# A change to a kernel

A Trainium2 kernel in raw Bass. Each change is traced through the code before it is run; then its result is given, and at the end why.

## The inputs

From the reference program:

~~~python
D_MODEL = 1024
BATCH = 1
SEQ = 512
DEPTH = 2
CHUNK = 64
D_HEAD = 64
QBLOCK = 128
ROPE_THETA = 10000.0
EPS = 1e-6
A_HEADS = 4
A_DV = 2 * D_HEAD
B_HEADS = 8
B_LOOKBACK = 8
B_BAND = (B_LOOKBACK + 1) * CHUNK
B_MAX_REL = 256
B_REL_SIZE = CHUNK + B_MAX_REL
C_HEADS = 4
C_DV = 2 * D_HEAD
N_BRANCH = 3
D_FF = 2816
A_QK = A_HEADS * 2 * D_HEAD
A_V = A_HEADS * A_DV
B_QKV = B_HEADS * D_HEAD
C_QK = C_HEADS * D_HEAD
C_V = C_HEADS * C_DV
SPLITS = (A_QK, A_QK, A_V, B_QKV, B_QKV, B_QKV, C_QK, C_QK, C_V, C_V, N_BRANCH * D_MODEL)
IN_COLS = sum(SPLITS)
DEPTH_2 = 1
ATT_HEADS = 8
ATT_HEAD_DIM = 64
ATT_WIDTH = ATT_HEADS * ATT_HEAD_DIM
ATT_PATTERNS = ((128, 1), (512, 4), (2048, 16))
ATT_BLOCK = 128
SSD_HEADS = 8
SSD_HEAD_DIM = 64
SSD_WIDTH = SSD_HEADS * SSD_HEAD_DIM
SSD_GROUPS = 2
SSD_STATE = 128
SSD_CHUNK = 128
SSD_CONV_CH = SSD_WIDTH + 2 * SSD_GROUPS * SSD_STATE
DT_MIN = 0.001
DT_MAX = 0.1
LRU_WIDTH = 512
LRU_BLOCKS = 8
LRU_C = 8.0
CONV_WIDTH = 4
def setup_inputs(seed=0):
    out = dict(first_inputs(seed))
    for name, value in second_inputs(seed + 1).items():
        if name != "x":
            out[name + "_2"] = value
    return out
def setup_inputs(seed=0):
    import zlib
    import numpy as np
    out = dict(_drawn_inputs(seed))
    spreads = {}
    factors = {'ffn1_norm': 3.103,
     'a_q_norm': 4.287,
     'a_k_norm': 4.213,
     'a_lambda_q1': 3.581,
     'a_subln': 9.904,
     'b_q_norm': 8.0,
     'b_k_norm': 8.0,
     'c_out_norm': 5.909,
     'ffn2_norm': 4.622,
     'ssd_conv_b_2': 17.988,
     'ssd_d_2': 37.432,
     'ssd_norm_2': 23.272,
     'lru_ba_2': 200.0,
     'lru_bx_2': 200.0,
     'a_lambda_q2': 3.668,
     'b_rel_bias': 2.902,
     'norm_mix_2': 5.355,
     'ssd_dt_bias_2': 4.889,
     'ssd_a_log_2': 5.742,
     'lru_conv_w_2': 26.016,
     'lru_conv_b_2': 64.0,
     'lru_wa_2': 64.0,
     'lru_wx_2': 41.296,
     'lru_lambda_2': 64.0,
     'norm_ffn_2': 8.0}
    for name, (base, spread) in spreads.items():
        noise = np.random.default_rng([zlib.crc32(name.encode()), seed]).standard_normal(out[name].shape)
        drawn = base * np.exp(spread * noise) if base else spread * noise
        out[name] = __import__('jax').numpy.asarray(drawn.astype(out[name].dtype))
    for name, factor in factors.items():
        out[name] = (out[name] * factor).astype(out[name].dtype)
    return out
~~~

## The kernel

This version passes the check below. Parts that the changes do not touch are left out, as marked.

~~~python
import math
from dataclasses import dataclass, field
import numpy as np
import concourse.bass as bass
from concourse import mybir
from concourse.alu_op_type import AluOpType as ALU
F32 = mybir.dt.float32
F32R = mybir.dt.float32r
ACT = mybir.ActivationFunctionType
P = 128
T = 512
D = 1024
KD = 8
KB = 1024
NEG = -1.0e30
# ... lines 16 to 29 left out
    at, out = 0, {}
# ... lines 31 to 40 left out
VEC, NVEC = vec_layout()
# ... lines 42 to 46 left out
class Steps:
    def __init__(self, nc, name, by=1):
        self.sem, self.by, self.n, self.at, self.counted = nc.alloc_semaphore(name), by, 0, {}, False
    def up(self, *keys):
        self.n += self.by
        for k in keys:
            if self.counted:
                assert self.at[k] == self.n, k
            else:
                assert k not in self.at, k
                self.at[k] = self.n
        return self.sem, self.by
    def sig(self, *keys):
        return self.sem, max(self.at[k] for k in keys) if self.counted else 0
    def total(self):
        return self.sem, max(self.at.values()) if self.counted else 0
# ... lines 63 to 65 left out
    def then_inc(self, sem, by):
        return self
    def wait_ge(self, sem, value):
        return self
# ... lines 70 to 76 left out
        self.engine, self.past = engine, {}
        self.dma_start = engine.dma_start
    def wait_ge(self, sem, value):
        if value > self.past.get(id(sem), 0):
            self.past[id(sem)] = value
            self.engine.wait_ge(sem, value)
# ... lines 83 to 161 left out
    def chunk(self, at, ticks, kt, n, loads, src, pre=(), post=(), gone=(), ext=False):
# ... lines 163 to 165 left out
        before = [self.mix(*x) for x in pre]
# ... lines 167 to 186 left out
    def fill(self, key, at, banks, chunks, need=None):
# ... lines 188 to 216 left out
        cs, at = [], self.now
# ... lines 218 to 221 left out
        banks = [2 * self.side, 2 * self.side + 1, 2 - 2 * self.side, 3 - 2 * self.side]
# ... lines 223 to 248 left out
def plan_ffn(p, st, keep):
    _, _, wd, l, _ = FFN[st]
    at = {}
# ... lines 252 to 258 left out
        at[0, name] = p.now
        p.fill((st, 0, name), p.now, banks, pieces(0, name, 8), need)
    def product(b, name, banks, need=None):
        at[b, name] = p.now
# ... lines 263 to 277 left out
    def down(g, last):
# ... lines 279 to 281 left out
        if last:
            steps = [(kb, m) for kb in range(2) for m in (0, 2, 4)] + [(0, 6), (1, 6)]
            home = {0: (4, 5), 2: (0, 1), 4: (2, 3), 6: (4, 5)}
        else:
            steps = [(kb, q + m) for q in (0, 4) for kb in range(2) for m in (0, 2)]
# ... lines 287 to 316 left out
    at["end"] = p.now
    return at
class Kernel:
    def __init__(self, nc, dram):
        self.nc, self.d = nc, dram
        self.bank = [nc.alloc_psum_tensor(f"bank{i}", [P, T], F32)[:, :] for i in range(8)]
        self.pe, self.act, self.dve = (Steps(nc, f"s_{n}_steps") for n in ("tensor", "scalar", "vector"))
# ... lines 324 to 330 stand in the diff
        for i in range(2):
            self.steps[f"table{i}"] = Steps(nc, f"s_table{i}_landed", 16)
            self.steps[f"swap{i}"] = Steps(nc, f"s_swap{i}_landed", 16)
        self.memory()
        self.layout()
    def sig(self, ref):
        return self.steps[ref[0]].sig(ref[1])
    def sb(self, name, cols, at, dt=F32):
        return self.nc.alloc_sbuf_tensor_at(f"k_{name}", [P, cols], dt, offset=at)[:, :]
    def memory(self):
# ... lines 341 to 349 left out
        hi, lo = sb("xh", 8 * T, xo, F32R), sb("xl", 8 * T, xo + 16 * KB, F32R)
        self.XN = [(tile(hi, i), tile(lo, i)) for i in range(8)]
        at = base + 48 * KB
# ... lines 353 to 357 left out
        self.C = C = sb("const", NCONST, at)
# ... lines 359 to 364 left out
        self.vec = sb("vec", NVEC, ph + 102 * KB)
        self.lamv = sb("lamv", 512, ph + 100 * KB)
# ... lines 367 to 398 left out
        self.XC, self.TAB2 = f("xc2", 4, 82), f("tab2", 2, 90)
# ... lines 400 to 406 stand in the diff
    def x_ready(self, st, k):
        if st == 0:
            return (f"x{k}", "x")
        before = st - 1
# ... lines 411 to 413 left out
        self.at = {}
        p.open_more(-9.0, None)
        for st in range(8):
# ... lines 417 to 424 left out
    def plan_mixer(self, p, st, l):
        at = {"start": p.now}
        out = lambda eng, job: (lambda m: (eng, ("out", st, job, m)))
        turns = lambda job: (lambda m: ("act" if m % 2 == 0 else "dve", ("out", st, job, m)))
        lin = lambda job, c0, n, eng: at.update({job: p.linear((st, job), "w_in", l, 0, KD, c0, n, out(eng, job))})
# ... lines 430 to 433 left out
        for job, c0 in (("bq", 1536), ("bk", 2048)):
# ... lines 435 to 455 left out
        at["end"] = p.now
        return at
    def plan_mixer2(self, p, st):
        at = {"start": p.now}
        turns = lambda job: (lambda m: ("act" if m % 2 == 0 else "dve", ("out", st, job, m)))
        def lin(job, c0, n, eng, name="w_in_2", r0=0, kts=KD):
            at[job] = p.linear((st, job), name, 0, r0, kts, c0, n, lambda m: (eng, ("out", st, job, m)))
        lin("q", 0, 512, "dve")
        lin("k", 512, 512, "act")
        lin("dt", 3072, 128, "dve")
        at["v"] = p.tokens((st, "v"), "w_in_2", 0, 1024, turns("v"))
# ... lines 467 to 479 stand in the diff
    def three(self, e, o, x, c, wh, wl, moving, first, end, ahead, marks):
        xh, xl, kx = x
        a, b = ((wh, wl), (xh, xl)) if moving else ((xh, xl), (wh, wl))
        e.wait_ge(*self.act.sig(("wh", c.i), ("xh",) + kx))
        e.matmul(o, a[0], b[0], start=first, stop=False, skip_group_check=True)
        e.wait_ge(*self.dve.sig(("xl",) + kx))
        if len(ahead) > 1:
            e.wait_ge(*self.sig(ahead[1]))
        if moving:
            e.matmul(o, wh, xl, start=False, stop=False, skip_group_check=True)
# ... lines 490 to 502 left out
    def pe_linear(self, e, groups, x, key):
        t, tile_ = groups[0].at, 0
        for g in groups:
            nt, k0, kts = len(g.banks), 0, sum(c.kt for c in g.chunks)
            for c in g.chunks:
                wh, wl = self.parts(c)
                for m in range(nt):
                    cols = slice(m * P, (m + 1) * P)
                    for k in range(c.kt):
                        yield t
                        t += 1
                        end, last = k0 + k == kts - 1, k == c.kt - 1
# ... lines 515 to 520 left out
    def pe_tokens(self, e, g, x, key):
        t, k0 = g.at, 0
        for c in g.chunks:
            wh, wl = self.parts(c)
            for m in range(4):
                s = slice(m * P, (m + 1) * P)
                for k in range(2):
                    yield t
                    t += 1
                    end = k0 + k == KD - 1
                    xh, xl, kx = x(k0 + k)
# ... lines 532 to 558 left out
    def pe_plain(self, e, st, name, row):
        g = self.p.group[st, 0, name]
        t, w = g.at, BLOCKS[0][1]
        for h, c in enumerate(g.chunks):
            wh, wl = self.parts(c)
            for m in range(4):
                for jj in range(2):
# ... lines 566 to 568 left out
                    end = row == "2" and j == 3
# ... lines 570 to 573 left out
    def pe_down(self, e, st, part, last):
        nf = BLOCKS[2 * part][1] // P
        steps = [(kb, m) for kb in range(2) for m in (0, 2, 4)] + [(0, 6), (1, 6)]
        if not last:
            steps = [(kb, q + m) for q in (0, 4) for kb in range(2) for m in (0, 2)]
        for kb, m0 in steps:
# ... lines 580 to 583 left out
            for m in range(2):
                cols = slice(m * P, (m + 1) * P)
                for k in range(nf):
                    yield t
                    t += 1
                    end, spent = kb == 1 and k == nf - 1, m == 1 and k == nf - 1
# ... lines 590 to 593 left out
    def pe_ffn(self, e, st):
# ... lines 595 to 599 left out
        for b in range(1, NB):
# ... lines 601 to 609 left out
            yield from self.pe_block(e, st, b, "P3", "S4", False)
        yield from self.pe_down(e, st, NB // 2 - 1, True)
    def pe_main(self, e):
        un = lambda st: (lambda k: self.UN[k] + ((st, "u", k),))
        xn = lambda st: (lambda k: self.XN[k] + ((st, "n", k),))
        for st in range(8):
# ... lines 616 to 618 left out
            elif st == 6:
                yield from self.pe_linear(e, at["q"], un(st), (st, "q"))
# ... lines 621 to 627 stand in the diff
                    yield from self.pe_linear(e, at["wo", g], y, (st, "wo", g))
            else:
# ... lines 630 to 649 left out
    def sp_main(self, e):
# ... lines 651 to 653 left out
        for n, (uid, count, free, source) in enumerate(self.p.transfers):
            for k in ahead.get(n, ()):
                e.dma_start(X3[:, k:k + 1, :], x[:, k:k + 1, :]).then_inc(*self.steps[f"x{k}"].up("x"))
# ... lines 657 to 661 left out
            e.dma_start(dst, src).then_inc(*self.steps[f"raw{uid}"].up(count))
        out = self.d["out"].rearrange("(k p) n -> p k n", p=P)
        for k in range(KD):
            e.wait_ge(*self.dve.sig(("y", k)))
            e.dma_start(out[:, k, :], self.X[k]).then_inc(*self.steps["out"].up(k))
        e.wait_ge(*self.steps["out"].here())
# ... lines 668 to 709 left out
        if st not in FFN:
# ... lines 711 to 715 left out
    def act_entry(self, e, st, k):
        s = self.SC[6 + k % 2]
        e.wait_ge(*self.sig(self.x_ready(st, k)))
        if st == 0:
            e.wait_ge(*self.steps["vec"].total())
# ... lines 721 to 772 left out
    def act_ffn_sums(self, e, st, q):
# ... lines 774 to 779 left out
        for name, src, key in (("S3", s, "ss"), ("S2", s, "s2"), ("S1", self.SC[9], "sq_"), ("S4", s, "s4")):
# ... lines 781 to 787 left out
            for i, j in enumerate(two):
                e.activation(self.SX[name][j][0], half(src, i), ACT.Copy).then_inc(*self.act.up(("xh", st, name, j)))
    def dve_ffn_sums(self, e, st, q):
        t = self.ffn_sums_ticks(st, q)
        s, d, qs, two = self.SC[6 + q], self.SC[8], self.SC[9], (2 * q, 2 * q + 1)
        def rests(name, src):
            for i, j in enumerate(two):
                hi, lo = self.SX[name][j]
                e.wait_ge(*self.act.sig(("xh", st, name, j)))
                e.tensor_tensor(lo, half(src, i), hi.bitcast(F32), ALU.subtract).then_inc(*self.dve.up(("xl", st, name, j)))
# ... lines 798 to 805 left out
        for i, j in enumerate(two):
            e.wait_ge(*self.dve.sig(("xl", st, "S3", j)))
# ... lines 808 to 813 left out
        if q:
            e.wait_ge(*self.dve.sig(("xl", st, "S1", 1)))
# ... lines 816 to 821 left out
        for i, j in enumerate(two):
            e.wait_ge(*self.dve.sig(("xl", st, "S1", two[1])))
# ... lines 824 to 840 left out
    def dve_plain(self, e, st):
        for t in range(4):
            yield self.at[st][0, "B22"] + 10.3 + 2 * t
            g = self.p.group[st, 0, "B22"]
            e.wait_ge(*self.pe.sig(("done", st, 0, "B22", t)))
# ... lines 846 to 849 left out
    def turned(self, b):
        if b == 0:
            return [(self.SC[t], ("up", t)) for t in range(4)]
# ... lines 853 to 859 stand in the diff
    def pe_turns(self, e, st, b):
        for q in range(BLOCKS[b][1] // P):
# ... lines 862 to 869 left out
            elif q > 1:
                e.wait_ge(*self.dve.sig(("xl", st, "h") + self.h_key(b, q - 2)))
            elif b:
                nf = BLOCKS[b - 1][1] // P
                back = nf - 2 + q if nf % 2 == 0 else nf - 1 - q
                e.wait_ge(*self.dve.sig(("xl", st, "h") + self.h_key(b - 1, back)))
# ... lines 876 to 879 left out
    def act_turns(self, e, st, b):
        for q in range(BLOCKS[b][1] // P):
# ... lines 882 to 887 left out
            e.activation(self.H[i][0], self.bank[6 + q % 2], ACT.Copy).then_inc(*self.act.up(("xh", st, "h", part, i)))
    def dve_turns(self, e, st, b):
        for q in range(BLOCKS[b][1] // P):
# ... lines 891 to 893 left out
            e.wait_ge(*self.act.sig(("xh", st, "h", part, i)))
            e.tensor_tensor(lo, self.bank[6 + q % 2], hi.bitcast(F32), ALU.subtract).then_inc(*self.dve.up(("xl", st, "h", part, i)))
# ... lines 896 to 898 left out
        w, banks = BLOCKS[b][1], self.p.group[st, b, "P1"].banks
# ... lines 900 to 1017 left out
                e.tensor_tensor(lo, self.SC[7 + (k - 1) % 2], hi.bitcast(F32), ALU.subtract).then_inc(*self.dve.up(("xl", st, "n", k - 1)))
    def qk_tiles(self, st):
        l, at, out = st // 3, self.at[st], []
        sg = 8 * l
        gains = {"aq": self.sm2[:, sg:sg + 1], "ak": self.vc(f"ak_{l}"), "bq": self.sm2[:, sg + 1:sg + 2], "bk": self.vc(f"bk_{l}")}
        for job in ("aq", "ak", "bq", "bk"):
# ... lines 1024 to 1035 left out
        for job, m, i, t, home, bank, gain, sums, s, r, mm_ in self.qk_tiles(st):
# ... lines 1037 to 1048 left out
        for job, m, i, t, home, bank, gain, sums, s, r, mm_ in self.qk_tiles(st):
# ... lines 1050 to 1072 left out
        for job, m, i, t, home, bank, gain, sums, s, r, mm_ in self.qk_tiles(st):
# ... lines 1074 to 1089 left out
        for job in ("cq", "ck"):
# ... lines 1091 to 1094 left out
    def pool_rotate(self, e, st):
        for n, (job, m, i, t, home, s) in enumerate(self.rotations(st)):
# ... lines 1097 to 1105 left out
            for r in range(0, P, 32):
                e.dma_start(s[r:r + 32, :], home[r ^ 32:(r ^ 32) + 32, :]).then_inc(*self.steps[f"swap{i % 2}"].up(("swap", st, job, m, r)))
    def dve_rotate(self, e, st, job, m, i, home, s):
        e.wait_ge(*self.steps[f"swap{i % 2}"].sig(("swap", st, job, m, 96)))
        e.wait_ge(*self.steps["const"].total())
# ... lines 1111 to 1115 left out
        for job, m, i, t, home, s in self.rotations(st):
# ... lines 1117 to 1133 left out
    def attention(self, st, kind):
        at = self.at[st]
        if kind == "a":
            start, end = at["start"] + 82.0, at["phase2"] - 18.0
            ring = lambda i: self.SC[(i // 2) % 4] if i % 2 == 0 else self.SC[4 + (i // 2) % 3]
            q = [(self.QKA[t], self.QKA[4 + t], self.LA[t], self.LA[4 + t]) + self.QKH[t % 2] for t in range(4)]
            ready = [(("dve", ("rot", st, "aq", t)), ("dve", ("rot", st, "ak", t))) for t in range(4)]
            v = lambda h, kt: self.QKA[8 + kt][:, h * P:(h + 1) * P]
            return dict(start=start, step=(end - start) / 37.0, ring=ring, q=q, ready=ready, v=v, dv=P, vjob="av", heads=1,
                        tab=lambda h: (self.TAB[1], ("table1", (st, "mask"))))
        ring = lambda i: self.SC[2 * ((i // 2) % 3) + i % 2]
        if kind == "b":
            start, end = at["phase2"] + 3.0, at["phase3"] - 1.0
            q = [(self.QKB[t], self.QKB[4 + t], self.LB[t], self.LB[4 + t]) + self.QKH[t % 2] for t in range(4)]
            ready = [(("dve", ("qn", st, "bq", t)), ("dve", ("qn", st, "bk", t))) for t in range(4)]
# ... lines 1149 to 1155 stand in the diff
        return dict(start=start, step=(end - start) / 37.0, ring=ring, q=q, ready=ready, v=v, dv=64, vjob="v", heads=2,
                    tab=lambda h: (self.TAB2[h % 2], (f"table{h % 2}", (st, "alibi", h))))
# ... lines 1158 to 1164 stand in the diff
                e.wait_ge(*self.pe.sig(("score", st, kind, 8 * t - 10)))
            elif kind == "b":
                e.wait_ge(*self.pe.sig(("score", st, "a", 30)))
            e.activation(qh, q, ACT.Copy).then_inc(*self.act.up(("qh", st, kind, t)))
            e.activation(kh, k, ACT.Copy).then_inc(*self.act.up(("kh", st, kind, t)))
# ... lines 1170 to 1176 stand in the diff
    def scores(self, e, outs, q, k, qcols, kcols, marks):
        qh, ql = q
        kh, kl = k
        for n, (x, y) in enumerate(((qh, kh), (ql, kh), (qh, kl))):
# ... lines 1181 to 1184 left out
    def pe_attention(self, e, st, kind):
        a = self.attention(st, kind)
# ... lines 1187 to 1326 left out
            e.tensor_tensor(y[t][1], self.bank[7], y[t][0].bitcast(F32), ALU.subtract).then_inc(*self.dve.up(("xl", st, "y", i, t), ("pair", st, kind, t)))
# ... lines 1328 to 1377 left out
        e.tensor_tensor(y[1], r, y[0].bitcast(F32), ALU.subtract).then_inc(*self.dve.up(("xl", st, "y", i, m)))
# ... lines 1379 to 1405 left out
        at = (0, 4 * P, 7 * P, 9 * P)
# ... lines 1407 to 1438 left out
        at = (0, 4 * P, 7 * P, 9 * P)
# ... lines 1440 to 1479 left out
                        e.tensor_tensor(self.MLO[k], dst, self.MHI[k].bitcast(F32), ALU.subtract).then_inc(*self.dve.up(("xl", st, "merged", k)))
# ... lines 1481 to 1488 left out
        for job in ("cq", "ck"):
# ... lines 1490 to 1521 left out
    def pool_tables(self, e, st):
        yield self.at[st]["start"] + 64.5
        e.wait_ge(*self.pe.sig(("done", st, "ak", 3)))
        e.dma_start(self.TAB[1], self.d["maskA"]).then_inc(*self.steps["table1"].up((st, "mask")))
        a = self.attention(st, "b")
        for h in range(8):
# ... lines 1528 to 1533 left out
            e.dma_start(self.TAB[s], self.d["relT"][st // 3, h]).then_inc(*self.steps[f"table{s}"].up((st, "rel", h)))
        r = self.retention_ticks(st)
        for h in range(4):
# ... lines 1537 to 1539 left out
            e.dma_start(self.TAB[s], self.d["decay"][h]).then_inc(*self.steps[f"table{s}"].up((st, "decay", h)))
    def m2_drains(self, st, job, n=1):
        at = self.at[st][job]
# ... lines 1543 to 1562 left out
    def dve_m2_xc(self, e, st):
        for j in range(2):
            for m, t, bank in self.m2_drains(st, ("xc", j)):
                yield t + 0.4
                e.wait_ge(*self.pe.sig(("done", st, ("xc", j), m)))
                self.conv_taps(e, bank, self.XC[2 * j + m], "lcw", "lcb", 2 * j + m, 4, [("out", st, ("xc", j), m)])
    def act_m2_gelu(self, e, st):
        for j in range(2):
            for m, t, bank in self.m2_drains(st, ("gelu", j)):
                yield self.at[st]["gelu", j][0].at + 16.4 + 0.1 * m
                e.wait_ge(*self.pe.sig(("done", st, ("gelu", j), m)))
                self.table(e, "gelu", False)
                e.activation(self.GE[2 * j + m], bank, ACT.Gelu_apprx_tanh).then_inc(*self.act.up(("out", st, ("gelu", j), m)))
# ... lines 1576 to 1587 left out
    def dve_m2_xbc(self, e, st):
        for m, t, bank in self.m2_drains(st, "xbc"):
            yield t + 0.4
            e.wait_ge(*self.pe.sig(("done", st, "xbc", m)))
            self.conv_taps(e, bank, self.CV[m], "cw", "cb", m, 8, [("out", st, "xbc", m)])
    def act_m2_xbc(self, e, st):
        for m, t, bank in self.m2_drains(st, "xbc"):
            yield t + 4.5
            e.wait_ge(*self.dve.sig(("out", st, "xbc", m)))
# ... lines 1597 to 1605 stand in the diff
            yield t + 5.0 * i
            e.wait_ge(*self.dve.sig(("out", st, ("xc", q), 1)))
            e.wait_ge(*self.steps["wb"].total())
# ... lines 1609 to 1615 stand in the diff
    def lru_tiles(self, m):
        i = m % 2
        return self.SC[6 + 2 * i], self.SC[7 + 2 * i], (self.AV[2 * m] if m < 2 else (self.ACC, self.R)[i])
    def act_lru(self, e, st, q):
        t, banks = self.lru_ticks(st, q), self.lru_banks(st, q)
        two = (2 * q, 2 * q + 1)
        sp, nsp = self.sm3[:, 296:300], self.sm3[:, 300:304]
        for i, m in enumerate(two):
# ... lines 1624 to 1626 left out
            if q:
                e.wait_ge(*self.dve.sig(("xl", st, "y", 1, m - 2)))
# ... lines 1629 to 1649 left out
        for m in two:
            r, g, a = self.lru_tiles(m)
            yield t + 20.0 + 3 * (m % 2)
            e.wait_ge(*self.dve.sig(("lru", st, m)))
            y = self.Y2[self.y2(1, m)]
            if m == 3:
                e.wait_ge(*self.pe.sig(("score", st, "m2", 30)))
            e.activation(y[0], r, ACT.Copy).then_inc(*self.act.up(("xh", st, "y", 1, m)))
    def dve_lru(self, e, st, q):
# ... lines 1659 to 1673 left out
        for m in two:
# ... lines 1675 to 1681 left out
            e.wait_ge(*self.act.sig(("out", st, ("gelu", m // 2), m % 2)))
            e.tensor_tensor(r, r, self.GE[m], ALU.mult).then_inc(*self.dve.up(("lru", st, m)))
            yield t + 21.0 + 3 * (m % 2)
            y = self.Y2[self.y2(1, m)]
            e.wait_ge(*self.act.sig(("xh", st, "y", 1, m)))
            e.tensor_tensor(y[1], r, y[0].bitcast(F32), ALU.subtract).then_inc(*self.dve.up(("xl", st, "y", 1, m)))
# ... lines 1688 to 1730 left out
    def dve_steps(self, e, st):
# ... lines 1732 to 1742 left out
        e.tensor_tensor(b3(s["dt"]), b3(b[:, 0:32]), bc8(self.vec[:, c:c + 8]), ALU.add).then_inc(*self.dve.up(("dtb", st)))
# ... lines 1744 to 1757 left out
    def act_steps(self, e, st):
# ... lines 1759 to 1763 left out
        e.activation(self.sm3[:, 256:264], self.vec[:, c:c + 8], ACT.Exp).then_inc(*self.act.up(("av", st)))
        yield t + 27.0
        e.wait_ge(*self.dve.sig(("decraw", st)))
        if self.loaded not in ("natural_log_exp_and_others", "exp_and_others"):
            self.table(e, "exp_and_others")
        e.activation(s["dec"], s["dec"], ACT.Exp).then_inc(*self.act.up(("dec", st)))
        e.activation(self.sm3[:, 264:296], s["tot"], ACT.Exp).then_inc(*self.act.up(("cdec", st)))
    def ssd_ticks(self, st):
        x = self.at[st]["xbc"]
        t = done_tick(x[1], 1)
        u = done_tick(x[3], 1)
# ... lines 1775 to 1782 stand in the diff
    def pe_ssd_setup(self, e, st):
        t = self.ssd_ticks(st)
        for c in range(4):
            yield t["xdt", c]
            b = self.bank[4 + c]
            e.wait_ge(*self.act.sig(("ct", st, 3)))
            e.wait_ge(*self.sig((("dve", ("max", st, "m2", 30)), ("dve", ("max", st, "m2", 31)), ("act", ("pt", st, "m2", 31)),
                                 ("dve", ("pair", st, "m2", 3)))[c]))
# ... lines 1791 to 1793 left out
        for g in range(2):
            yield t["bc", g]
            e.wait_ge(*self.act.sig(("ct", st, 6 + g)))
            e.wait_ge(*self.dve.sig(("xdt", st, 2 * g + 1)))
# ... lines 1798 to 1804 left out
    def pe_ssd_state(self, e, st):
        t = self.ssd_ticks(st)
        for c in range(3):
            yield t["state", c]
            e.wait_ge(*self.dve.sig(("xdc", st, c)))
# ... lines 1810 to 1824 left out
    def dve_ssd_setup(self, e, st):
        t, s = self.ssd_ticks(st), self.ssd_steps()
        r3 = lambda a: a.rearrange("p (h n) -> p h n", h=8)
        for c in range(4):
            yield t["xdt", c] + 0.8
            e.wait_ge(*self.pe.sig(("xT", st, c)))
            e.wait_ge(*self.dve.sig(("dt", st)))
            e.tensor_tensor(r3(self.XDT[c]), r3(self.bank[4 + c]), self.spread(s["dt"], c), ALU.mult).then_inc(*self.dve.up(("xdt", st, c)))
        for c in range(3):
            yield t["state", c] - 1.0
            e.wait_ge(*self.act.sig(("dec", st)))
# ... lines 1836 to 1843 stand in the diff
            if c == 0:
                e.tensor_copy(self.PRV[0], self.bank[7]).then_inc(*self.dve.up(("prev", st, 0)))
# ... lines 1846 to 1848 left out
            e.tensor_tensor(r3(self.PRV[c]), r3(self.PRV[c - 1]), self.spread(self.sm3[:, 264:296], c), ALU.mult).then_inc(*self.dve.up())
            e.wait_ge(*self.dve.here())
            e.tensor_tensor(self.PRV[c], self.PRV[c], self.bank[7], ALU.add).then_inc(*self.dve.up(("prev", st, c)))
# ... lines 1852 to 1854 left out
    def pe_ssd_heads(self, e, st):
        t, s = self.ssd_ticks(st), self.ssd_steps()
        for q in range(4):
            for j in range(2):
                h = 2 * q + j
                yield t["head", q] + 0.5 * j
# ... lines 1861 to 1867 left out
                    i = e.matmul(b[:, c * P:(c + 1) * P], col, self.tri, start=True, stop=True, skip_group_check=True)
                i.then_inc(*self.pe.up(("seg", st, h)))
# ... lines 1870 to 1876 stand in the diff
                e.wait_ge(*self.dve.sig(("lc", st, h)))
                e.wait_ge(*self.dve.sig(("prev", st, 2)))
                for c in range(4):
                    x = slice(c * P, (c + 1) * P)
                    i = e.matmul(o[base:base + 64, x], self.XDT[c][:, h * 64:(h + 1) * 64], L[:, x], start=c == 0, stop=c == 0, skip_group_check=True)
                    if c:
                        i = e.matmul(o[base:base + 64, x], self.PRV[c - 1][:, h * 64:(h + 1) * 64], C[:, x], start=False, stop=True,
                                     skip_group_check=True)
                i.then_inc(*self.pe.up(("y", st, h)))
    def act_ssd_heads(self, e, st):
        t = self.ssd_ticks(st)
        for q in range(4):
            for j in range(2):
# ... lines 1890 to 1892 left out
                e.wait_ge(*self.pe.sig(("seg", st, h)))
# ... lines 1894 to 1902 left out
    def dve_ssd_heads(self, e, st):
        t, s = self.ssd_ticks(st), self.ssd_steps()
        for q in range(4):
            for j in range(2):
# ... lines 1907 to 1910 left out
                e.wait_ge(*self.steps["seg"].total())
                e.wait_ge(*self.dve.sig(("ncs", st)))
                for c in range(4):
                    x = slice(c * P, (c + 1) * P)
                    i = e.scalar_tensor_tensor(out=L[:, x], in0=self.bank[4 + j][:, x], scalar=s["ncs"][:, c * 8 + h:c * 8 + h + 1],
                                               in1=self.SEG[:, x], op0=ALU.add, op1=ALU.add)
                    i.then_inc(*self.dve.up(*([("lmask", st, h)] if c == 3 else [])))
            for j in range(2):
                h = 2 * q + j
                L, C = self.ssd_tiles(h)
                yield t["head", q] + 4.2 + 0.8 * j
                e.wait_ge(*self.act.sig(("ct", st, 6 + h // 4)))
# ... lines 1923 to 1929 stand in the diff
            e.wait_ge(*self.dve.here())
            e.scalar_tensor_tensor(out=x, in0=x, scalar=0.5, in1=self.Z2[q], op0=ALU.mult, op1=ALU.mult).then_inc(*self.dve.up(("yg", st, q)))
    def pe_ssd_norm(self, e, st, g):
        yield self.ssd_ticks(st)["norm", g]
# ... lines 1934 to 1936 left out
    def act_ssd_norm(self, e, st, g):
        t = self.ssd_ticks(st)["norm", g]
        for j in range(2):
# ... lines 1940 to 1948 stand in the diff
        self.table(e, "natural_log_exp_and_others")
        self.act_rstd(e, self.R, self.bank[7], 1.0 / 256, 1, ("srstd", st, g))
        for j in range(2):
            m = 2 * g + j
            yield t + 4.0 + j
            e.wait_ge(*self.dve.sig(("sn", st, m)))
# ... lines 1955 to 1957 left out
            e.activation(y[0], self.CV[m], ACT.Copy).then_inc(*self.act.up(("xh", st, "y", 2, m)))
    def dve_ssd_norm(self, e, st, g):
# ... lines 1960 to 1967 left out
        for j in range(2):
            m = 2 * g + j
            e.scalar_tensor_tensor(out=self.CV[m], in0=self.CV[m], scalar=self.vc("sn", m), in1=self.R, op0=ALU.mult,
                                   op1=ALU.mult).then_inc(*self.dve.up(("sn", st, m)))
        for j in range(2):
# ... lines 1973 to 1975 left out
            e.wait_ge(*self.act.sig(("xh", st, "y", 2, m)))
            e.tensor_tensor(y[1], self.CV[m], y[0].bitcast(F32), ALU.subtract).then_inc(*self.dve.up(("xl", st, "y", 2, m)))
    def dve_m2_out(self, e, st):
        for part in range(3):
            for m in range(KD):
                g = self.at[st]["wo", part][m // 2]
                yield done_tick(g, m % 2) + 0.4
                before = ("dve", ("x", st, part - 1, m)) if part else self.x_ready(st, m)
                self.dve_residual(e, st, part, m, 1.0, ("done", st, "wo", part, m), g.banks[m % 2], before)
# ... lines 1985 to 1987 left out
    def act_m2_out(self, e, st):
        for m in range(KD):
# ... lines 1990 to 2002 stand in the diff
            yield self.at[st]["start"] + 34.0 if t == 0 else a["start"] + (8 * t - 0.4) * a["step"]
# ... lines 2004 to 2012 stand in the diff
        e.memset(self.WB, 0.0).then_inc(*self.dve.up(("wbzero", st)))
    def table(self, e, name, put=True):
# ... lines 2015 to 2023 left out
    def act_start(self, e):
        yield -20.0
        e.dma_start(self.vec, self.d["vpack"]).then_inc(*self.steps["vec"].up("vec"))
# ... lines 2027 to 2029 left out
    def dve_start(self, e):
# ... lines 2031 to 2034 left out
        for k in range(KD):
            yield -8.8 + 2.0 * (k // 2) + 0.1 * k
            if k == 0:
                e.wait_ge(*self.steps["vec"].total())
                e.wait_ge(*self.pe.sig(("warm", 3)))
            self.dve_entry(e, 0, k)
    def pool_start(self, e):
# ... lines 2042 to 2048 stand in the diff
        self.act_softplus(e, self.sm3[:, 296:300], self.sm3[:, 300:304], ("lamexp",))
# ... lines 2050 to 2053 left out
    def dve_params(self, e):
        c = lambda i: self.sm2[:, i:i + 1]
        yield 4.2
        e.wait_ge(*self.steps["vec"].total())
        for i, n in enumerate(("n1_0", "n2_0", "n1_1", "n2_1", "nf2")):
            c0 = VEC[n][0] + 4
            e.tensor_scalar(self.neg[:, 4 * i:4 * i + 4], self.vec[:, c0:c0 + 4], -1.0, None, ALU.mult).then_inc(*self.dve.up())
        lam = VEC["lam"][0]
        e.tensor_scalar(self.sm3[:, 296:300], self.vec[:, lam:lam + 4], -1.0, None, ALU.mult).then_inc(*self.dve.up(("lamneg",)))
# ... lines 2063 to 2067 left out
            e.tensor_scalar(c(o + 2), self.vc(f"sub_{l}"), 1.0 - lam_init, None, ALU.mult).then_inc(*self.dve.up())
        for l in range(2):
# ... lines 2070 to 2076 stand in the diff
                                   c(o + 5)).then_inc(*self.dve.up(("lamdot", l)))
        yield 24.0
# ... lines 2079 to 2112 left out
        for st in FFN:
            s += [self.pe_ffn_norm(e, st)] + [self.pe_turns(e, st, b) for b in range(NB)]
        for st in (1, 4, 6):
            s.append(self.pe_mixer_norm(e, st))
        for st in (1, 4):
            s += [self.pe_qk(e, st), self.pe_attention(e, st, "a"), self.pe_attention(e, st, "b"), self.pe_heads(e, st, "a"),
                  self.pe_retention(e, st), self.pe_heads(e, st, "c")]
        s += [self.pe_attention(e, 6, "m2"), self.pe_steps(e, 6), self.pe_lru(e, 6, 0), self.pe_lru(e, 6, 1), self.pe_ssd_setup(e, 6),
              self.pe_ssd_state(e, 6), self.pe_ssd_heads(e, 6), self.pe_ssd_norm(e, 6, 0), self.pe_ssd_norm(e, 6, 1)]
# ... lines 2122 to 2126 left out
        for st in FFN:
            s += [self.act_ffn_norm(e, st), self.act_ffn_sums(e, st, 0), self.act_ffn_sums(e, st, 1), self.act_plain(e, st),
                  self.act_blocks(e, st), self.act_downs(e, st)] + [self.act_turns(e, st, b) for b in range(NB)]
        for st in (1, 4):
# ... lines 2131 to 2136 left out
              self.act_attention(e, 6, "m2"), self.act_pairs(e, 6, "m2", 0), self.act_steps(e, 6), self.act_m2_gelu(e, 6),
# ... lines 2138 to 2142 left out
        for st in FFN:
            s += [self.dve_ffn_norm(e, st), self.dve_ffn_sums(e, st, 0), self.dve_ffn_sums(e, st, 1), self.dve_plain(e, st),
                  self.dve_blocks(e, st), self.dve_downs(e, st)] + [self.dve_turns(e, st, b) for b in range(NB)]
        for st in (1, 4):
# ... lines 2147 to 2152 left out
              self.dve_halves(e, 6, "m2"), self.dve_attention(e, 6, "m2"), self.dve_pairs(e, 6, "m2", 0), self.dve_steps(e, 6),
# ... lines 2154 to 2159 left out
        for st in (1, 4):
# ... lines 2161 to 2187 left out
def constants():
# ... lines 2189 to 2208 left out
    alibi = np.stack([np.where(ok, -s * r + np.log(np.maximum(cnt, 1)), NEG) for s in slopes]).astype(f)
    seg = np.tile(np.where(np.arange(P)[None, :] >= p, 0.0, NEG), (1, 4)).astype(f)
# ... lines 2211 to 2214 left out
def host_arrays(inp):
# ... lines 2216 to 2246 left out
    lam = np.concatenate([a[f"a_lambda_{n}"][l] for l in range(2) for n in ("q1", "k1", "q2", "k2")])
# ... lines 2248 to 2264 left out
~~~

## The check

Each version is built for the chip and then run in the instruction-level simulator with its race detector on. The run must end, and the outputs must be finite and agree with the reference within bounds. A version can fail by a data race, a semaphore race, a deadlock, NaN or inf, wrong values, a read of memory that it has not written, or a refusal by the build. The simulator fills memory that was never written with NaN and refuses most reads of bytes that still belong to an earlier tile.

## Change 1, to the kernel above

~~~diff
--- before.py
+++ after.py
@@ -324,7 +324,7 @@
         self.steps = {"pe": self.pe, "act": self.act, "dve": self.dve}
         for i in range(RAW + XRAW):
             self.steps[f"raw{i}"] = Steps(nc, f"s_raw{i}_landed", 16)
-        for n in ("vec", "const", "wb", "seg", "out"):
+        for n in ("vec", "const", "lam", "wb", "seg", "out"):
             self.steps[n] = Steps(nc, f"s_{n}_landed", 16)
         for i in range(KD):
             self.steps[f"x{i}"] = Steps(nc, f"s_x{i}_landed", 16)
@@ -400,7 +400,7 @@
         self.WB = sb("wbd", 8 * P, ph + 94 * KB)
         self.QKH2 = [tuple(f("qkh2", 2, 98, F32R)), tuple(f("qki2", 2, 44, F32R))]
         self.CV, self.XDT, self.BTK, self.CBT = f("cv2", 8, 48), f("xdt", 4, 64), f("btk", 2, 72), f("cbt", 2, 76)
-        self.PRV, self.XDC, self.SEG = f("prv", 3, 80), f("xdc", 1, 86)[0], f("seg", 1, 88)[0]
+        self.PRV, self.XDC, self.SEG = f("prv", 3, 80), f("xdc", 1, 90)[0], f("seg", 1, 92)[0]
     def vc(self, n, i=0):
         c = VEC[n][0] + i
         return self.vec[:, c:c + 1]
@@ -467,13 +467,13 @@
         for j in range(2):
             lin(("gelu", j), 3080 + 256 * j, 256, "act")
             lin(("xc", j), 3592 + 256 * j, 256, "dve")
+        lin("xbc", 2048, 1024, "dve")
         lin("z", 1536, 512, "dve")
-        lin("xbc", 2048, 1024, "dve")
         for g, r0 in enumerate((0, 1024, 512)):
             if g == 2:
                 p.open_more(p.now, ("pe", ("spent", len(p.chunks) - 1)))
             at["wo", g] = p.linear((st, "wo", g), "w_out_2", 0, r0, 4, 0, D, lambda m, g=g: ("dve", ("x", st, g, m)))
-        at["z"][1].need, at["xbc"][1].need = [("act", ("i", st, 1))], [("act", ("i", st, 3))]
+        at["xbc"][1].need, at["wo", 0][0].need = [("act", ("i", st, 1))], [("act", ("i", st, 3))]
         p.drained[4], p.drained[5] = (("dve", ("lmask", st, h)) for h in (6, 7))
         at["end"] = p.now
         return at
@@ -621,7 +621,7 @@
                 yield from self.pe_linear(e, at["k"], xn(st), (st, "k"))
                 yield from self.pe_linear(e, at["dt"], xn(st), (st, "dt"))
                 yield from self.pe_tokens(e, at["v"], xn(st), (st, "v"))
-                for job in (("gelu", 0), ("xc", 0), ("gelu", 1), ("xc", 1), "z", "xbc"):
+                for job in (("gelu", 0), ("xc", 0), ("gelu", 1), ("xc", 1), "xbc", "z"):
                     yield from self.pe_linear(e, at[job], xn(st), (st, job))
                 for g in range(3):
                     y = lambda k, g=g: self.Y2[self.y2(g, k)] + ((st, "y", g, k),)
@@ -853,7 +853,7 @@
         _, u, v, _, _ = self.ffn_tiles(b)
         return [(u[0], ("h", b, 0)), (u[1], ("h", b, 1)), (v[0], ("h", b, 2)), (v[1], ("h", b, 3))]
     def turn_tick(self, st, b, q):
-        return (self.at[st][0, "B22"] + 20.0 if b == 0 else self.at[st][b, "P3"] + 12.0) + 1.6 * q
+        return (self.at[st][0, "B22"] + 30.0 if b == 0 else self.at[st][b, "P3"] + 12.0) + 1.6 * q
     def h_key(self, b, q):
         nf = BLOCKS[b][1] // P
         return b // 2, (b % 2) * nf + q
@@ -1149,7 +1149,7 @@
             v = lambda h, kt: self.QKB[8 + kt][:, h * 64:(h + 1) * 64]
             return dict(start=start, step=(end - start) / 37.0, ring=ring, q=q, ready=ready, v=v, dv=64, vjob="bv", heads=2,
                         tab=lambda h: (self.TAB[h % 2], (f"table{h % 2}", (st, "rel", h))))
-        start, end = at["start"] + 56.0, at["z"][1].at + 12.0
+        start, end = at["start"] + 56.0, at["xbc"][1].at + 8.0
         q = [(self.QK2[t], self.QK2[4 + t], self.L2[t], self.L2[4 + t]) + self.QKH2[t % 2] for t in range(4)]
         ready = [(("dve", ("out", st, "q", t)), ("act", ("out", st, "k", t))) for t in range(4)]
         v = lambda h, kt: self.QK2[8 + kt][:, h * 64:(h + 1) * 64]
@@ -1158,7 +1158,7 @@
     def act_halves(self, e, st, kind):
         a = self.attention(st, kind)
         for t, (q, k, ql, kl, qh, kh) in enumerate(a["q"]):
-            yield a["start"] + (8 * t - 2.5) * a["step"]
+            yield a["start"] + (8 * t - 8.0 if t else -2.5) * a["step"]
             for ref in a["ready"][t]:
                 e.wait_ge(*self.sig(ref))
             if t > 1:
@@ -1170,7 +1170,7 @@
     def dve_halves(self, e, st, kind):
         a = self.attention(st, kind)
         for t, (q, k, ql, kl, qh, kh) in enumerate(a["q"]):
-            yield a["start"] + (8 * t - 2.0) * a["step"]
+            yield a["start"] + (8 * t - 7.5 if t else -2.0) * a["step"]
             e.wait_ge(*self.act.sig(("kh", st, kind, t)))
             e.tensor_tensor(ql, q, qh.bitcast(F32), ALU.subtract).then_inc(*self.dve.up())
             e.tensor_tensor(kl, k, kh.bitcast(F32), ALU.subtract).then_inc(*self.dve.up(("kl", st, kind, t)))
@@ -1597,9 +1597,9 @@
             self.table(e, "silu", False)
             e.activation(self.CV[m], self.CV[m], ACT.Silu).then_inc(*self.act.up(("ct", st, m)))
     def lru_ticks(self, st, q):
-        return self.at[st]["z"][q].at + (2.0 if q == 0 else 18.0)
+        return (self.at[st]["xbc"][0].at if q == 0 else self.at[st]["z"][1].at) + 2.0
     def lru_banks(self, st, q):
-        return self.at[st]["xc", 1][0].banks if q == 0 else self.at[st]["z"][1].banks
+        return self.at[st]["xc", 1][0].banks if q == 0 else self.at[st]["z"][0].banks
     def pe_lru(self, e, st, q):
         t, banks = self.lru_ticks(st, q), self.lru_banks(st, q)
         for i, m in enumerate((2 * q, 2 * q + 1)):
@@ -1609,7 +1609,7 @@
             if i:
                 e.wait_ge(*self.act.sig(("i", st, m - 1)))
             else:
-                e.wait_ge(*self.dve.sig(("out", st, ("xc", 1), 1) if q == 0 else ("out", st, "z", 3)))
+                e.wait_ge(*self.dve.sig(("out", st, ("xc", 1), 1) if q == 0 else ("out", st, "z", 1)))
             e.matmul(self.bank[banks[0]], self.WB[:, m * P:(m + 1) * P], self.XC[m], start=True, stop=True, skip_group_check=True)
             e.matmul(self.bank[banks[1]], self.WB[:, (4 + m) * P:(5 + m) * P], self.XC[m], start=True, stop=True,
                      skip_group_check=True).then_inc(*self.pe.up(("ri", st, m)))
@@ -1775,8 +1775,8 @@
         out = {("xdt", c): t + 8.0 + 3 * c for c in range(4)}
         out.update({("bc", g): u + 6.0 + 1.5 * g for g in range(2)})
         out.update({("state", c): u + 10.0 + 4.5 * c for c in range(3)})
-        out.update({("head", q): u + 14.6 + 7.5 * q for q in range(4)})
-        out.update({("norm", g): out["head", 2 * g + 1] + 13.0 for g in range(2)})
+        out.update({("head", q): u + 38.6 + 7.5 * q for q in range(4)})
+        out.update({("norm", g): out["head", 2 * g + 1] + 16.0 for g in range(2)})
         return out
     def spread(self, a, c):
         return a[:, c * 8:c * 8 + 8].rearrange("p (h o) -> p h o", o=1).broadcast_to([P, 8, 64])
@@ -1836,8 +1836,7 @@
             if c:
                 e.wait_ge(*self.pe.sig(("state", st, c - 1)))
             else:
-                e.wait_ge(*self.act.sig(("xh", st, "y", 1, 3)))
-                e.wait_ge(*self.dve.sig(("xl", st, "y", 1, 3), ("xdt", st, 3)))
+                e.wait_ge(*self.dve.sig(("xl", st, "y", 1, 1), ("xdt", st, 3)))
             e.tensor_tensor(r3(self.XDC), r3(self.XDT[c]), self.spread(s["dec"], c), ALU.mult).then_inc(*self.dve.up(("xdc", st, c)))
             yield t["state", c] + 1.5
             e.wait_ge(*self.pe.sig(("state", st, c)))
@@ -1870,7 +1869,7 @@
             for j in range(2):
                 h = 2 * q + j
                 L, C = self.ssd_tiles(h)
-                yield t["head", q] + 6.5 + 0.8 * j
+                yield t["head", q] + 9.0 + 0.8 * j
                 o, base = self.bank[6], 64 * j
                 if j == 0:
                     e.wait_ge(*self.dve.sig(("skip", st, q - 1)) if q else self.act.sig(("btk", st, 1)))
@@ -1923,7 +1922,7 @@
                 e.tensor_tensor(C, C, self.CV[6 + h // 4], ALU.mult).then_inc(*self.dve.up())
                 e.wait_ge(*self.act.sig(("lexp", st, h), ("cbt", st, h // 4)))
                 e.tensor_tensor(L, L, self.CBT[h // 4], ALU.mult).then_inc(*self.dve.up(("lc", st, h)))
-            yield t["head", q] + 9.0
+            yield t["head", q] + 12.0
             e.wait_ge(*self.pe.sig(("y", st, 2 * q + 1)))
             x = self.CV[q]
             e.scalar_tensor_tensor(out=x, in0=x, scalar=self.vc("dsk", q), in1=self.bank[6], op0=ALU.mult, op1=ALU.add).then_inc(*self.dve.up(("skip", st, q)))
@@ -1940,9 +1939,7 @@
             m = 2 * g + j
             yield t - 7.5 * (1 - j) - 3.0
             e.wait_ge(*self.dve.sig(("yg", st, m)))
-            e.wait_ge(*self.dve.sig(("rs", 6, "sn", 0) if g else ("lru", st, 3)))
-            if g == 0 and j == 0:
-                e.wait_ge(*self.act.sig(("xh", st, "y", 1, 3)))
+            e.wait_ge(*self.dve.sig(("rs", 6, "sn", 0) if g else ("xl", st, "y", 1, 3)))
             e.activation(self.SC[8 + j], self.CV[m], ACT.Square).then_inc(*self.act.up(("ysqr", st, m)))
         yield t + 1.0
         e.wait_ge(*self.pe.sig(("ysum", st, g)))
@@ -1990,13 +1987,6 @@
             yield done_tick(self.at[st]["wo", 2][m // 2], m % 2) + 0.9
             self.act_entry(e, st + 1, m)
     def pool_m2(self, e, st):
-        yield self.at[st]["start"] + 33.0
-        e.wait_ge(*self.dve.sig(("wbzero", st)))
-        for i, n in enumerate(("lru_wa_2", "lru_wx_2")):
-            for m in range(4):
-                for j in range(2):
-                    o = (i * 4 + m) * P + j * 64
-                    e.dma_start(self.WB[j * 64:j * 64 + 64, o:o + 64], self.d[n][0, 2 * m + j]).then_inc(*self.steps["wb"].up((i, m, j)))
         a = self.attention(st, "m2")
         for h in range(8):
             t, s = h // 2, h % 2
@@ -2004,9 +1994,18 @@
             if t:
                 e.wait_ge(*self.dve.sig(("max", st, "m2", 8 * t - 2 + s)))
             e.dma_start(self.TAB2[s], self.d["alibi"][h]).then_inc(*self.steps[f"table{s}"].up((st, "alibi", h)))
-        yield self.lru_ticks(st, 1) + 25.0
-        e.wait_ge(*self.dve.sig(("xl", st, "y", 1, 3)))
+            if h == 1:
+                self.pool_gates(e, st)
+        yield a["start"] + 34.0 * a["step"]
+        e.wait_ge(*self.dve.sig(("max", st, "m2", 31)))
         e.dma_start(self.SEG, self.d["segmask"]).then_inc(*self.steps["seg"].up("seg"))
+    def pool_gates(self, e, st):
+        e.wait_ge(*self.dve.sig(("wbzero", st)))
+        for i, n in enumerate(("lru_wa_2", "lru_wx_2")):
+            for m in range(4):
+                for j in range(2):
+                    o = (i * 4 + m) * P + j * 64
+                    e.dma_start(self.WB[j * 64:j * 64 + 64, o:o + 64], self.d[n][0, 2 * m + j]).then_inc(*self.steps["wb"].up((i, m, j)))
     def dve_wb(self, e, st):
         yield self.at[st]["start"] + 10.0
         e.wait_ge(*self.dve.sig(("r", st)))
@@ -2042,7 +2041,7 @@
         yield -20.0
         e.wait_ge(*self.steps["x7"].sig("x"))
         e.dma_start(self.C, self.d["cpack"]).then_inc(*self.steps["const"].up("const"))
-        e.dma_start(self.lamv, self.d["lampack"]).then_inc(*self.steps["const"].up("lam"))
+        e.dma_start(self.lamv, self.d["lampack"]).then_inc(*self.steps["lam"].up("lam"))
     def act_params(self, e):
         yield 21.8
         e.wait_ge(*self.dve.sig(("lamneg",)))
@@ -2070,7 +2069,7 @@
             o = 8 * l
             yield 20.0 + 0.1 * l
             s, lv = self.SC[5], self.lamv[:, l * 256:(l + 1) * 256]
-            e.wait_ge(*self.steps["const"].total())
+            e.wait_ge(*self.steps["lam"].total())
             e.wait_ge(*self.dve.here())
             e.tensor_tensor_reduce(s[:, 0:64], lv[:, 0:64], lv[:, 64:128], 1.0, 0.0, ALU.mult, ALU.add, c(o + 4)).then_inc(*self.dve.up())
             e.tensor_tensor_reduce(s[:, 64:128], lv[:, 128:192], lv[:, 192:256], 1.0, 0.0, ALU.mult, ALU.add,
~~~

### Trace

**1. Hunks in order.**
- `__init__`: a new semaphore "lam".
- `memory`: XDC moves 86→90 KB and SEG 88→92 KB.
- `plan_mixer2`: xbc is placed before z, and the `need` overrides move.
- `pe_main`: the job order follows.
- `turn_tick`, block 0: +20→+30.
- `attention` m2: end becomes `at["xbc"][1].at + 8.0`.
- `act_halves`/`dve_halves`: earlier for t≥1.
- `lru_ticks`, `lru_banks`, `pe_lru`: q=1 moves onto z[0]'s banks.
- `ssd_ticks`: heads and norms are later relative to xbc.
- `dve_ssd_setup`: weaker wait before XDC.
- `pe_ssd_heads`, `dve_ssd_heads`: y and skip are later inside a head.
- `act_ssd_norm`: wait becomes xl y 1 3.
- `pool_m2`: gate DMAs go after alibi 1, and SEG loads earlier.
- `pool_start`/`dve_params`: lampack signals "lam".

**2. "lam".** One DMA, `up("lam")`, gives 16. The printed reader of `lamv`, `dve_params`, now waits `self.steps["lam"].total()`, which is 16. "const" is left with one DMA. Its remaining readers wait `total()`, so the constant pack is still covered. The separate semaphore also means neither DMA's partial increments can stand in for the other's, which the Trainium skill's DMA page warns about for shared semaphores. Closed.

**3. New addresses.** A tile of 512 fp32 is 2 KiB. XC is 82–90, TAB2 90–94, WB 94–98. XDC now equals TAB2[0] and SEG equals TAB2[1]; both were on XC[2] and XC[3]. PRV[1] and PRV[2] still lie on XC[0] and XC[1]. No byte of WB is touched.

**4. Is TAB2[1] still read when SEG lands?** Alibi h goes to slot h%2 and its reload waits `max 8t-2+s`, so slot 0's last use is max 30 and slot 1's is max 31. SEG's DMA waits `("max", st, "m2", 31)`. The DVE's read of SEG waits `self.steps["seg"].total()`. Closed.

**5. Is TAB2[0] still read when XDC is written?** `xdc 0` waits xdt 3. That needs xT 3, whose PE step waits `("pair", st, "m2", 3)`, and xT 0 waits max 30. The table read is over by semaphore. Later `xdc c` waits state c-1. Closed.

**6. Removed waits on xh/xl y 1 3.** They protected XC[2] and XC[3], which XDC and SEG no longer use. PRV[1] and PRV[2] need XC[0] and XC[1] free, and `("xl", st, "y", 1, 1)` follows the whole q=0 LRU. What shares PRV[0] at 80–82 is in left-out lines.

**7. Banks after the reorder.** Let the two-bank groups alternate sides a and b.
- Old: xc1 b, z0 a, z1 b, xbc0 a, xbc1 b.
- New: xc1 b, xbc0 a, xbc1 b, xbc2 a, xbc3 b, z0 a, z1 b, wo0.0 a.

LRU q=0 borrows xc1's banks (b), whose next owner is xbc1: need `("act", ("i", st, 1))`. LRU q=1 borrows z0's banks (a), whose next owner is wo0.0: need i 3. The old assignments on z1 and xbc1 agree with the same alternation.

**8. Do the overrides lose a drain?** wo0.0 no longer names z's drain. But i 3 follows ri 3, ri 3 follows i 2, and ri 2 follows `("out", st, "z", 1)`, the last tile of z0. Likewise i 1 follows out (xc,1),1. Closed.

**9. Ticks and cycles.** Let u be the end of xbc3. z0 runs u..u+16 and z1 u+16..u+32. LRU q=1 starts at u+18 on PE, after z0's matmuls. Its last xl is at u+42. Heads start at u+38.6. wo group 1, which reads the LRU result, comes after wo group 0, so about u+64. No backward wait appears in printed lines.

**10. xbc drains come earlier. Can CV (48–64 KB) still hold attention operands?** CV[0] is drained by `dve_m2_xbc`, which waits only done(xbc, m). Taking xbc1 at about tick 216, attention runs from 56 to 224 in 37 steps of about 4.5, so score 31 is near 197. TensorE matmuls complete in program order, as the Trainium skill's TensorE page states, so done(xbc,0) carries every score. A value-operand read near steps 33–35 would be around 206–215, which is close. Whether the values share those bytes is in lines 367–398, which are left out.

**11. Seg of q+1 now has an earlier tick than y of q.** Seg is at head+7.5 and 8.0, y at head+9.0 and 9.8; y used to be at 6.5 and 7.3. Does L or C get overwritten before y reads it? `lmask` waits for seg h, which still carries y up to pair q-1, since `pe_ssd_heads` is one generator. That is enough if `ssd_tiles` rotates four heads. `ssd_tiles` and lines 1907–1910 are left out. The norm taking SC[8] and SC[9] fits four heads in SC[0..7], but does not prove it. Bank 6 is covered: y waits skip q-1.

**12. Cycle check for heads.** DVE order is lc q, then skip q, then lc(q+1), since `dve_ssd_heads` is one generator. y q needs lc q and skip q-1, all earlier. There is no cycle.

**13. LRU beside heads.** m=2 uses SC[6] and SC[7], with xl at u+39; head 3 would start at u+46.1. m=3 uses SC[8] and SC[9]; the norm's Square now waits xl y 1 3, which itself waited for ACT's xh. R is written after that too. Closed for the norm.

**14. Halves.** For t=2 the tick is step 8 and the wait is score 6; for t=3, step 16 and score 14. Both are earlier on PE. For t=1 in m2, k's tile 1 is done near 48 and the tick is 56. For kinds a and b the producers' ticks are left out.

**15. Pool.** `pool_gates` is a plain call with no yield. It waits wbzero (start+10), before the alibi tick of start+34. `pe_lru` still waits `wb.total()`. Closed.

**16. Turns.** B22's last drain is at +16.3 and turns now run +30 to +34.8, waiting the same keys. Only slack changes, as far as printed.

**17. Weighing.** No printed line fails. The riskiest printed access is XDC and SEG on TAB2, closed by `("max", st, "m2", 31)` and the xdt 3 chain. The open risks are the L/C rotation in step 11 and the CV overlay in step 10; either would surface as a data race. The waits moved consistently with the buffers, so a pass is forecast.

Verdict before the run: it passes the check (chance of passing: 71 in 100).

### Result

The version failed with a data race.

~~~text
RaceCondition: Single-core race (core 0)
READ(k_lc_99) without proper synchronization with prior op WRITE(k_tab2_109) that updates s_table1_landed to 240, but this READ only waited on s_table1_landed >= 208. The prior op is SDMA packets on SWDGE queue 0 (qPoolDynamic) engines 0,1,2,3,4,5,6,7,8,9,10,11,12,13,14,15 (#125 on engine 0).
Prior Instruction I-1388 :  PL DMACopy out=[dt.float32@k_tab2_109_set+512:[[1024, 128], [1, 512]]] in=[dt.float32@in_alibi_set+65536:[[512, 128], [1, 512]]] queue=qPoolDynamic mode=Copy oob_is_err=True cce_op=AluOpType.bypass single_packet=False ant_dge_precooked=False  update:S[s_table1_landed]+=16
Current Instruction I-22533 :  PE Matmult out=[dt.float32@bank6_set:[[512, 128], [1, 512]]] in=[dt.float32r@k_qkh_100_set+1024:[[2048, 64], [1, 512]], dt.float32r@k_lc_99_set+1536:[[2048, 64], [1, 128]]] start_tensor_calc=False stop_tensor_calc=False tile_size=(64, 128) tile_position=(0, 0) 
~~~

## Trying a fix

The write named is the load of alibi 1 into `TAB2[1]`: offset 65536 is one 128 by 512 table, and it raises `s_table1_landed` to 240. Per earlier stage with attention, table1 counts the mask, four odd `rel` and two odd `decay` loads, so 7 × 16 = 112; two stages give 224, and alibi 1 makes 240. The reader is a PE matmul on `k_lc_99` that has waited only for 208, so it is likely a retention matmul of stage 4, whose tile shares bytes with `TAB2[1]`. For h of 0 and 1 the loop in `pool_m2` waits for nothing. The `wbzero` wait at its head, which follows `("r", st)`, held both loads back until the change moved it into `pool_gates`, after alibi 1. A repair has to restore that wait before alibi 0 and alibi 1 alike, while the gate loads stay behind them.

~~~diff
--- before.py
+++ after.py
@@ -1994,4 +1994,6 @@
             if t:
                 e.wait_ge(*self.dve.sig(("max", st, "m2", 8 * t - 2 + s)))
+            else:
+                e.wait_ge(*self.dve.sig(("wbzero", st)))
             e.dma_start(self.TAB2[s], self.d["alibi"][h]).then_inc(*self.steps[f"table{s}"].up((st, "alibi", h)))
             if h == 1:
~~~

Both first alibi loads again follow `wbzero`, the wait that stood before them in the passing kernel, so neither can land on stage 4's tiles. The signal is planned at start + 10 and the loads at start + 34, so no cycle appears, and no count or address changes. The weight lies on what the early stop hid in stage 6: CV written at the first xbc drains before the attention's end, and the L and C tiles, both resting on left-out lines. Chance of passing: 71 in 100.

The patched version passed the check.

The pass confirms that the missing `wbzero` wait was the fault and that no second one lay behind it in the simulated run; the patched version was not run on a chip. The patch cures it: both loads again stand behind the wait that held them before, while the gate DMAs stay after alibi 1. It gives up nothing the change named; the wait left in `pool_gates` is now redundant. Naming the reader as retention rests on left-out lines.

## Why change 1 failed

A yielded tick orders instructions while the queues are emitted; at run time only `wait_ge` holds an instruction back for another engine's work. Before the change, every DMA of `pool_m2` stood behind its first wait on the Pool queue, and `dve_wb` signals `wbzero` only after `("r", st)` of stage 6. A chip could be harmed: engines run independently and meet only at semaphores, so the load could overwrite LC before TensorE reads it.

The trace in hindsight. Step 15 went wrong: "It waits wbzero (start+10), before the alibi tick of start+34." It compared two ticks and took them as run-time order, but wbzero is signalled on DVE, and Pool in the failing version waits for it only after the first two alibi loads. Step 17's "No printed line fails" and "The waits moved consistently with the buffers" fall with it, since the lines at fault are printed. The removed first lines of `pool_m2`, set beside the `if t:` that skips h = 0 and 1, show two DMAs with no wait before them in `pool_m2`. Listing the waits that left with the moved block would have exposed this.

Step 4 asked only whether TAB2's last use was over before SEG; no step asked who held TAB2's bytes before its first load. Step 1 said that the gate DMAs move, without saying that the wait moves with them.

Step 13 calls u+46.1 the start of head 3; it is the tick of pair 1, whose first head is 2. Step 10's tick 216 for xbc1 is its place in the old order: by the printed loops q, k, dt, v and the gelu and xc jobs take 168 ticks and xbc0 16 more, so, unless left-out planner lines add gaps, xbc1 now begins at start+184 and attention ends near 192; its question stays the same. The open questions of steps 10 and 11 did not fail: the patched version keeps those lines unchanged.

To carry over. When a block that begins with a wait is moved down an engine's queue, list every instruction that used to sit behind that wait and find what now orders its reads and writes against the work that the wait covered, the previous owner's use of the same bytes included; a planner tick is not such an order.
